# A change to a kernel

A Trainium2 kernel in raw Bass. Each change is traced through the code before it is run; then its result is given, and at the end why.

## The inputs

From the reference program:

~~~python
D_MODEL = 1024
BATCH = 1
SEQ = 1024
DEPTH = 1
CHUNK = 64
MIX_WIDTH = D_MODEL
CONV_WIDTH = MIX_WIDTH // 2
CONV_KERNEL = 31
HGRN_WIDTH = MIX_WIDTH - CONV_WIDTH
HGRN_HEAD_DIM = 128
HGRN_HEADS = HGRN_WIDTH // HGRN_HEAD_DIM
IN_WIDTH = 2 * CONV_WIDTH + 4 * HGRN_WIDTH
D_FF = -(-8 * D_MODEL // (3 * 256)) * 256
N_MOD = 6
EPS = 1e-6
kernel_name = "hymba_conformer_hgrn2_adaln_block"
_drawn_inputs = setup_inputs
def setup_inputs(seed: int = 0) -> dict:
    key = jax.random.key(seed)
    ks = jax.random.split(key, 20)
    nrm = lambda k, shape, s: jax.random.normal(k, shape, jnp.float32) * s
    gain = lambda k, shape: 1.0 + nrm(k, shape, 0.05)
    return {
        "x": nrm(ks[0], (BATCH, SEQ, D_MODEL), 1.0),
        "c": nrm(ks[1], (BATCH, D_MODEL), 1.0),
        "w_ada": nrm(ks[2], (DEPTH, D_MODEL, N_MOD * D_MODEL), D_MODEL ** -0.5),
        "b_ada": nrm(ks[3], (DEPTH, N_MOD * D_MODEL), 0.02),
        "g_pre_mix": gain(ks[4], (DEPTH, D_MODEL)),
        "g_post_mix": gain(ks[5], (DEPTH, D_MODEL)),
        "w_in": nrm(ks[6], (DEPTH, D_MODEL, IN_WIDTH), D_MODEL ** -0.5),
        "conv_w": nrm(ks[7], (DEPTH, CONV_KERNEL, CONV_WIDTH), CONV_KERNEL ** -0.5),
        "conv_b": nrm(ks[8], (DEPTH, CONV_WIDTH), 0.02),
        "conv_ln_g": gain(ks[9], (DEPTH, CONV_WIDTH)),
        "conv_ln_b": nrm(ks[10], (DEPTH, CONV_WIDTH), 0.02),
        "hgrn_lower_bounds": nrm(ks[11], (DEPTH, HGRN_WIDTH), 0.1),
        "hgrn_norm_g": gain(ks[12], (DEPTH, HGRN_HEAD_DIM)),
        "w_out": nrm(ks[13], (DEPTH, MIX_WIDTH, D_MODEL), MIX_WIDTH ** -0.5),
        "g_pre_ffn": gain(ks[14], (DEPTH, D_MODEL)),
        "g_post_ffn": gain(ks[15], (DEPTH, D_MODEL)),
        "w_ffn_in": nrm(ks[16], (DEPTH, D_MODEL, 2 * D_FF), D_MODEL ** -0.5),
        "w_ffn_out": nrm(ks[17], (DEPTH, D_FF, D_MODEL), D_FF ** -0.5),
    }
def setup_inputs(seed=0):
    import zlib
    import numpy as np
    out = dict(_drawn_inputs(seed))
    spreads = {}
    factors = {'conv_b': 6.503, 'conv_ln_g': 2.985, 'conv_ln_b': 8.0, 'hgrn_norm_g': 3.073}
    for name, (base, spread) in spreads.items():
        noise = np.random.default_rng([zlib.crc32(name.encode()), seed]).standard_normal(out[name].shape)
        drawn = base * np.exp(spread * noise) if base else spread * noise
        out[name] = __import__('jax').numpy.asarray(drawn.astype(out[name].dtype))
    for name, factor in factors.items():
        out[name] = (out[name] * factor).astype(out[name].dtype)
    return out
~~~

## The kernel

This version passes the check below. Parts that the changes do not touch are left out, as marked.

~~~python
from contextlib import ExitStack
import concourse.bass as bass
from concourse import mybir
F32 = mybir.dt.float32
F32R = mybir.dt.float32r
BF16 = mybir.dt.bfloat16
I32 = mybir.dt.int32
ALU = mybir.AluOpType
ACT = mybir.ActivationFunctionType
AX_X = mybir.AxisListType.X
ds = bass.ds
P = 128
D = 1024
S = 1024
KT = D // P
TT = S // P
HALF = 512
HALF_COLUMNS = (slice(0, HALF), slice(HALF, 2 * HALF))
QUARTERS = [slice(n * HALF // 2, (n + 1) * HALF // 2) for n in range(4)]
CHUNK = 64
TAPS = 31
HEADS = 4
# ... lines 23 to 26 left out
EPS = 1e-6
HALVES = [1, 2, 4, 8, 16, 32, 64]
RAW = 2
WS = 3
N_IN = 6 * 4
N_OUT = KT
ROW_C, ROW_BADA, ROW_GPRE1, ROWS_FIRST, ROW_GPOST1, ROW_GPRE2, ROW_GPOST2 = 0, 8, 56, 64, 64, 72, 80
ROW_CB, ROW_LNG, ROW_LNB, ROW_LB, ROW_NG, ROWS = 88, 92, 96, 100, 104, 105
CONV_KINDS = (("gate", 4), ("val", 0), ("i", 16), ("f", 12), ("q", 8))
CHUNKS = [(kind, t, base + t) for t in range(4) for kind, base in CONV_KINDS] + [("og", t, 20 + t) for t in range(4)]
SLOTS = ["VT", "VT", "DIAG", "DIAG", "S", "M"] + ["S"] * 6 + ["KDT", "KDT", "C", "C", "O", "O", "OT", "OT"]
ACT_SLOTS = ("VT", "KDT", "O", "OT")
PLACES = [1, 1, 4, 4, 7, 10, 10, 13, 16, 19, 22, 25, 28, 28, 30, 30, 33, 34, 39, 39]
PLACES_LAST = [0, 0, 3, 3, 5, 7, 7, 9, 11, 13, 15, 17, 19, 19, 21, 21, 24, 25, 30, 31]
# ... lines 41 to 48 stand in the diff
TAP_STEPS = 2 * (TAPS - len(LATE_TAPS))
TAPS_FIRST = [42, 35, 35, 42]
# ... lines 51 to 62 left out
OPERAND = [A11, A12, S3, S4, S1, A22, S2]
PRODUCT_OF = [OPERAND.index(n) for n in range(7)]
TILES = 4
# ... lines 66 to 68 left out
def weight_places():
    at = {"a0": 0, "b0": 1, "b1": 2, "a1": 3, "s1": 4, "s2": 5, "s4": 6}
    spare = 7
    made = {}
    for e in range(E0, FFT + 1):
        at["s3"] = at["b0"]
        made[e] = at
# ... lines 76 to 88 left out
class Tally:
    def __init__(self, eng, sem):
        self.eng, self.sem, self.n = eng, sem, 0
    def done(self, instruction):
        instruction.then_inc(self.sem, 1)
        self.n += 1
    def wait(self, behind=0):
        self.eng.wait_ge(self.sem, self.n - behind)
# ... lines 97 to 105 left out
    return sum(SLOTS[m] in kinds for m in range(n))
A_HEAD = slot_count(ACT_SLOTS, len(SLOTS))
# ... lines 108 to 113 stand in the diff
    w_out_d = t_in["w_out"].rearrange("l (kt p) n -> (l p) kt n", p=P)
    w_up_d = t_in["w_ffn_in"].rearrange("l (kt p) n -> (l p) kt n", p=P)
    w_down_d = t_in["w_ffn_out"].rearrange("l (f p) n -> (l p) f n", p=P)
    gg_d = nc.dram_tensor("gg_rows", (2, D), F32).ap()
    ctx = ExitStack()
    with ctx:
        def sem(name):
            return ctx.enter_context(nc.semaphore(name))
        def group(specs):
            made = []
            with ExitStack() as place:
                for name, shape, dt in specs:
                    made.append(place.enter_context(nc.sbuf_tensor(name, shape, dt)))
            return made
        def keep(name, shape, dt=F32):
            return ctx.enter_context(nc.sbuf_tensor(name, shape, dt))
        ident = keep("ident", [P, P])
        ones = keep("ones", [P, P])
# ... lines 132 to 136 left out
        vec = keep("vec", [P, ROWS])
        conv_w_col = keep("conv_w_col", [P, TAPS * CT])
        mod = keep("mod", [P, 48])
        cond = keep("cond", [P, KT])
        gs = keep("gs", [P, 2, KT])
        gg = keep("gg", [P, 2, KT])
        lb_tmp = keep("lb_tmp", [P, 4, HEADS])
        one_less_lb = keep("one_less_lb", [P, HEADS])
        ss = keep("ss", [P, 4, TT])
# ... lines 146 to 152 stand in the diff
        raw = keep("raw", [P, RAW, D])
        w_hi = keep("w_hi", [P, WS, D], F32R)
        w_lo = keep("w_lo", [P, WS, D], F32R)
        ha_hi = keep("ha_hi", [P, 4, S], F32R)
# ... lines 157 to 164 stand in the diff
            ("on", [P, TT, P], F32), ("ot", [P, HEADS, S], F32), ("y4", [P, CT, S], F32), ("og", [P, S], F32),
            ("ada", [P, 2, D], F32), ("acc", [P, D], F32), ("sg", [P, S], F32), ("u", [P, S + TAPS - 1], F32),
            ("masks_late", [P, len(HALVES), P // 2], F32), ("keys", [P, 2, HALF], F32), ("late_taps", [P, S], F32), ("late_next", [P, 2, S], F32)])
        ln_sum_, ln_sum_sq, ln_sq = sg, u[:, 0:S], ada
        wo_hi, wo_lo, x1, xs, tail_tmp = group([
            ("wo_hi", [P, N_OUT - WS, D], F32R), ("wo_lo", [P, N_OUT - WS, D], F32R), ("x1", [P, TT, D], F32),
            ("xs", [P, 4, D], F32), ("tail_tmp", [P, 2, D], F32)])
        _, early_full = group([("before_early_full", [P, 2 * (N_OUT - WS) + TT + 6, D], F32),
# ... lines 173 to 177 left out
        _, t_lo_f, _, gate = group([("before_t_lo_f", [P, TT + 2 + 6, D], F32), ("t_lo_f", [P, 3, 4, HALF], F32),
# ... lines 179 to 181 left out
        pair = [ctx.enter_context(nc.psum_tensor(f"pair{i}", [P, S], F32)) for i in range(4)]
        def bank(i):
            return pair[i // 2][:, (i % 2) * HALF:(i % 2 + 1) * HALF]
# ... lines 185 to 189 left out
        vec_turned = sem("vec_turned")
        vec_ready = sem("vec_ready")
# ... lines 192 to 204 stand in the diff
        full_act = sem("full_act")
        hi_ready = sem("hi_ready")
        h_ready = sem("h_ready")
        raw_loaded = [sem(f"raw_loaded{i}") for i in range(RAW)]
        w_split = sem("w_split")
# ... lines 210 to 355 left out
        def turn_group(g):
            return g % KT, g // KT
# ... lines 358 to 369 stand in the diff
                eng.wait_ge(s_, n)
            eng.sem_inc(passed, 1)
        block = ctx.enter_context(nc.Block())
        @block.sync
        def _(sp):
            def load(g, src, ready):
                if ready is not None:
                    apart(sp, (w_split, ready))
                sp.dma_start(raw[:, g % RAW, :] if src.shape[1] != KT else
                             raw[:, g % RAW, :].rearrange("p (kt c) -> p kt c", kt=KT), src
                             ).then_inc(raw_loaded[g % RAW], 16)
            def load_chunk(g):
                ready = g - 1 if g >= RAW else None
                if g < N_IN:
                    base = CHUNKS[g][2]
                    load(g, w_in_d[:, :, base * P:(base + 1) * P], ready)
                else:
                    n = g - N_IN
                    load(g, w_out_d[:, OUT_K[n]:OUT_K[n] + 1, :], ready)
            def load_ada(n):
# ... lines 390 to 396 left out
                t, j = divmod(n, KT)
# ... lines 398 to 420 stand in the diff
                if 0 < g < N_IN + WS - 4:
                    load_chunk(g + 4)
                for n in ada_rows(g):
                    load_ada(n + 2)
            def load_gain(call, dst):
                sp.dma_start(dst, gg_d[call:call + 1, :].to_broadcast([P, D])).then_inc(gg_loaded, 16)
# ... lines 427 to 441 left out
            def load_half(e, k):
                base = e * P + (D_FF if k[0] == "b" else 0)
                rows = slice(0, 4) if k[1] == "0" else slice(4, 8)
# ... lines 445 to 512 left out
        def _(pool):
# ... lines 514 to 554 left out
            def split_at(g):
                split(g, 16 * (g // RAW + 1), None if g < WS else g - WS + 1)
# ... lines 557 to 563 left out
            def add_late_tap(t, n):
                pool.wait_ge(late_product, len(LATE_TAPS) * t + n + 1)
                for h, cols in enumerate(HALF_COLUMNS):
                    if n > 1:
                        pool.wait_ge(late_added, LATE_SUMS * t + 2 * (n - 1) + h - 1)
                    pool.tensor_tensor(late_taps[:, cols], late_taps[:, cols], late_next[:, (n - 1) % 2, cols], ALU.add
                                       ).then_inc(late_added, 1)
            def mix_head(t):
                pool.wait_ge(act_slots, A_HEAD * (t + 1))
                pool.wait_ge(*chunk_freed(20 + t))
# ... lines 574 to 585 stand in the diff
                if g > 20:
# ... lines 587 to 726 left out
        def _(act):
            me = Tally(act, act_self)
            def root_mean_square(src, junk, col, which, count):
                me.done(act.activation(junk, src, ACT.Square, accum_out=ss[:, which, col:col + 1]))
                me.wait()
                return act.activation(rs[:, which, col:col + 1], ss[:, which, col:col + 1], ACT.Sqrt,
                                      scale=1.0 / count, bias=EPS)
            a = lambda t, n: t.rearrange("l (r c) -> (l r) c", c=P)
            act.dma_start(rows_a[ROW_C:ROW_C + KT, :], a(t_in["c"], KT)).then_inc(c_loaded, 16)
            act.dma_start(rows_a[ROW_BADA:ROW_BADA + 48, :], a(t_in["b_ada"], 48)).then_inc(first_loaded, 16)
            act.dma_start(rows_a[ROW_GPRE1:ROW_GPRE1 + KT, :], a(t_in["g_pre_mix"], KT)).then_inc(first_loaded, 16)
            for row, name, n in ((ROW_GPOST1, "g_post_mix", 8), (ROW_GPRE2, "g_pre_ffn", 8), (ROW_GPOST2, "g_post_ffn", 8),
# ... lines 739 to 741 left out
                act.dma_start(rows_a[row:row + n, :], a(t_in[name], n)).then_inc(vec_loaded, 16)
            act.dma_start(rows_b[:, :], t_in["conv_w"].rearrange("l j (t c) -> (l j t) c", c=P)).then_inc(vec_loaded, 16)
            act.wait_ge(c_turned, 1)
            act.activation(cond[:, :], bank(7)[:, 0:KT], ACT.Silu).then_inc(cond_ready, 1)
            def hi_parts(call, full, groups):
# ... lines 747 to 781 stand in the diff
                act.wait_ge(w_used, g - WS + 1)
                act.activation(w_hi[:, g % WS, :], raw[:, g % RAW, :], ACT.Copy).then_inc(hi_done, 1)
            def evacuate(g):
                kind, t, _ = CHUNKS[g]
# ... lines 786 to 797 left out
                elif kind == "f":
# ... lines 799 to 804 left out
                    act.activation(f[:, :], f[:, :], ACT.Identity, scale=one_less_lb[:, t:t + 1],
                                   bias=lb_tmp[:, 2, t:t + 1]).then_inc(fk_ready, 1)
# ... lines 807 to 879 left out
            def late_products(t, some):
                for n in some:
# ... lines 882 to 889 left out
                    act.activation(dst, u[:, j:j + S], ACT.Copy, scale=tap_weight(j, t)).then_inc(late_product, 1)
            def ln_step(piece):
                if 20 <= piece < 24:
# ... lines 893 to 898 left out
                    act.activation(ln_sq[:, t % 2, :], y4[:, t, :], ACT.Square).then_inc(ln_act, 1)
                if piece == 28:
                    act.wait_ge(ln_pe, 2)
                    act.activation(pair[2][:, :], pair[2][:, :], ACT.Ln, scale=1.0 / (CT * P), bias=EPS).then_inc(ln_act, 1)
# ... lines 903 to 909 stand in the diff
                for piece in range(0 if period else 16, 40 if period < 4 else 32):
# ... lines 911 to 931 left out
            def swish(t):
                act.wait_ge(ln_dve, CT + t + 1)
                act.activation(y4[:, t, :], y4[:, t, :], ACT.Silu, scale=vec[:, ROW_LNG + t:ROW_LNG + t + 1],
                               bias=vec[:, ROW_LNB + t:ROW_LNB + t + 1]).then_inc(ln_act, 1)
# ... lines 936 to 1031 left out
            def operands_behind(e, s):
# ... lines 1033 to 1039 left out
                first = 0 if e >= E0 else 2
                if s == first:
                    operand_high(bk, S1, u2a, (op_sum, 4 * bk + 2))
# ... lines 1043 to 1049 stand in the diff
            operand_high(0, A11, u1, u1_ready(0))
            operand_high(0, S3, s3_raw, (op_sum, 1))
# ... lines 1052 to 1086 left out
        def _(dve):
# ... lines 1088 to 1092 left out
            def other_vectors():
                dve.wait_ge(vec_turned, 2)
                me.done(dve.tensor_copy(vec[:, ROWS_FIRST:ROWS], bank(7)[:, ROWS_FIRST:ROWS]))
                me.done(dve.tensor_copy(conv_w_col[:, :], bank(7)[:, P:P + TAPS * CT]))
                me.wait()
                lbv = vec[:, ROW_LB:ROW_LB + HEADS]
                dve.tensor_tensor(lb_tmp[:, 0, :], lbv, lbv, ALU.subtract).then_inc(vec_ready, 1)
            def lower_bounds():
                dve.wait_ge(cond_ready, 2)
                me.done(dve.reciprocal(lb_tmp[:, 2, :], lb_tmp[:, 1, :]))
                me.wait()
                me.done(dve.tensor_tensor(lb_tmp[:, 3, :], lb_tmp[:, 1, :], lb_tmp[:, 2, :], ALU.mult))
                me.wait()
                me.done(dve.tensor_tensor(lb_tmp[:, 2, :], lb_tmp[:, 3, :], lb_tmp[:, 3, :], ALU.subtract))
                me.wait()
                dve.tensor_scalar(one_less_lb[:, :], lb_tmp[:, 2, :], -1.0, 1.0, ALU.mult, ALU.add).then_inc(vec_ready, 1)
            def normalise(dst, src, col, which):
# ... lines 1110 to 1195 stand in the diff
                                      ALU.subtract).then_inc(h_ready, 1)
# ... lines 1197 to 1212 stand in the diff
            dve.wait_ge(p_clear, 1)
            def gated(t):
# ... lines 1215 to 1220 left out
                dve.tensor_tensor(backwards(u[:, :], TAPS - 1 + HALF), sg[:, HALF:S].rearrange("p (i n) -> p i n", n=P),
                                  val[:, HALF:S].rearrange("p (i n) -> p i n", n=P), ALU.mult).then_inc(u_evac, 1)
# ... lines 1223 to 1376 left out
            def mix_low(n, src):
                kt = OUT_K[n]
                hi, lo = (ha_hi, ha_lo) if kt < 4 else (hb_hi, hb_lo)
# ... lines 1380 to 1391 left out
            def scaled_product(i, src, dst, count, gain=ggb):
                dve.wait_ge(tail_ss, count)
                me.done(dve.reciprocal(rs[:, 1, i:i + 1], rs[:, 1, i:i + 1]))
                me.wait()
                dve.scalar_tensor_tensor(out=dst, in0=src, scalar=rs[:, 1, i:i + 1], in1=gain[:, :],
                                         op0=ALU.mult, op1=ALU.mult).then_inc(tail_read, 1)
            def residual(i):
# ... lines 1399 to 1402 left out
                dve.wait_ge(x1_loaded[i // 2], 16)
                dve.tensor_tensor(x1[:, i, :], x1[:, i, :], tail_tmp[:, 1, :], ALU.add).then_inc(tail_done, 1)
# ... lines 1405 to 1411 stand in the diff
                if i in (4, 5):
                    modulate(1, modulated_to, range(4 * (i - 4), 4 * (i - 3)))
# ... lines 1414 to 1417 left out
            def conv_product(e):
                dve.wait_ge(gate_silu, e + 1)
                dve.wait_ge(w_used, chunk_at("U", e) + 1)
                for dst, cols in ((u2[e], slice(HALF, S)), (u1, slice(0, HALF))):
                    dve.tensor_tensor(dst[:, :], gate[:, cols], gu_pair(e, 1)[:, cols], ALU.mult).then_inc(conv_u, 1)
# ... lines 1423 to 1493 left out
            def operands_behind(e, s):
# ... lines 1495 to 1511 left out
                if s == 1:
# ... lines 1513 to 1524 stand in the diff
            dve.wait_ge(t_full, 4)
# ... lines 1526 to 1590 left out
        def _(pe):
# ... lines 1592 to 1595 left out
            pe.wait_ge(cond_ready, 1)
# ... lines 1597 to 1602 left out
            def turn_tiles(call, src, groups):
                for g in groups:
                    kt, half = turn_group(g)
                    if g >= 4:
# ... lines 1607 to 1675 stand in the diff
                for s_, (w, x) in enumerate(steps):
                    for half in range(2):
                        cols = slice(half * HALF, (half + 1) * HALF)
                        i_ = pe.matmul(dst[:, cols], w, x[:, cols], start=first and s_ == 0, stop=last and s_ == 2)
                return i_
            def project(dst, slot):
                for kt in range(KT):
                    hi, lo = (ha_hi, ha_lo) if kt < 4 else (hb_hi, hb_lo)
# ... lines 1684 to 1686 left out
            def pe_slot(t, n):
# ... lines 1688 to 1692 left out
                kind = SLOTS[n]
# ... lines 1694 to 1774 left out
            def out_tile(i, steps):
                tokens = slice(i * P, (i + 1) * P)
                for n in steps:
# ... lines 1778 to 1781 left out
                    hi, lo = (ha_hi, ha_lo) if kt < 4 else (hb_hi, hb_lo)
# ... lines 1783 to 1807 left out
                i_ = out_tile(i, range(WS))
# ... lines 1809 to 1815 stand in the diff
                w = slice(kt * P, (kt + 1) * P)
                wh, wl = w_hi[:, slot, w], w_lo[:, slot, w]
                for s_, (a, x) in enumerate([(wh, hi), (wh, lo), (wl, hi)]):
                    i_ = pe.matmul(dst[:, cols], a, x[:, kt % 4, cols], start=kt == 0 and s_ == 0,
                                   stop=kt == KT - 1 and s_ == 2)
                return i_
            def gate_up(e):
                for n in range(2):
                    g = chunk_at("GU"[n], e)
                    pe.wait_ge(w_split, g + 1)
# ... lines 1826 to 1871 left out
            def end_tile(m):
# ... lines 1873 to 1883 left out
                for n, at in enumerate((S3, A22) if i >= TILES else (A11, A12)):
                    hi, lo = op_hi[:, at, tokens], op_lo[:, at, tokens]
# ... lines 1886 to 1893 left out
            pe.wait_ge(w_split, F0 + 1)
# ... lines 1895 to 1897 left out
            pe.wait_ge(w_split, F0 + 2)
            pe.wait_ge(tail_read, TT)
            for kt in range(KT):
                if kt == 3:
                    turn_tiles(1, xs, range(8, 11))
                project_part(pair[1], (F0 + 1) % WS, kt, 0)
# ... lines 1904 to 1910 stand in the diff
                        i_.then_inc(w_used, 1)
# ... lines 1912 to 1926 left out
def kernel(**inputs):
# ... lines 1928 to 1931 left out
    def late_turns_backwards(a):
        a = np.array(a).reshape(2, 4, P, D)
        a[1] = a[1, :, ::-1].copy()
        return a.reshape(1, S, D)
    arrays, t_in = {}, {}
    for name, shape in _SHAPES:
        a = np.ascontiguousarray(inputs[name])
# ... lines 1939 to 1944 stand in the diff
    build(nc, t_in, out)
    result = run_bass_kernel_spmd(nc, [arrays], core_ids=[0])
    return late_turns_backwards(result.results[0]["out"])
~~~

## The check

Each version is built for the chip and then run in the instruction-level simulator with its race detector on. The run must end, and the outputs must be finite and agree with the reference within bounds. A version can fail by a data race, a semaphore race, a deadlock, NaN or inf, wrong values, a read of memory that it has not written, or a refusal by the build. The simulator fills memory that was never written with NaN and refuses most reads of bytes that still belong to an earlier tile. The race detector takes semaphore waits and drains, with what follows from them, as order. Queue order serves between TensorE's matmuls and transposes, except in the row-tile case below; on another engine it does not order a compute instruction's write after an earlier compute instruction's read, whatever the distance. It also counts as data races, when nothing orders them, two engines on one PSUM bank and 32-partition quadrant, reads included; two matmuls from different row tiles of one tiling mode into one bank and quadrant; and two Pool instructions in which different Q7 cores both read or both write the same 16 partitions, the cores being counted from each operand's start partition. A wait on an engine's compute instruction covers its earlier compute instructions. Most reads of SBUF or PSUM bytes last written under another tensor's name are refused, padding included.

## Change 1, to the kernel above

~~~diff
--- before.py
+++ after.py
@@ -41,8 +41,10 @@
 KEYS_FOR = {2: 4, 4: 6, 6: 7, 7: 8, 8: 9, 9: 10, 10: 11}
 U_AT = 16
 OUT_HIGH = 5
-ADA_RING = 3
-GROUPS = [(0, 0), (1, 0), (0, 1), (1, 1)] + [(kt, half) for kt in range(2, KT) for half in range(2)]
+BLOCKS = [[0], [1], [2, 3], [4, 5], [6, 7]]
+BLOCK_OF = [b for b, kts in enumerate(BLOCKS) for _ in kts]
+ROWS_ACT = 5
+H0 = KT + 1
 M_SLOT = 5
 LATE_TAPS = range(27, 31)
 LATE_SUMS = 2 * (len(LATE_TAPS) - 1)
@@ -108,6 +110,7 @@
 D_HEAD = len(SLOTS) - A_HEAD
 def build(nc, t_in, out):
     x_d = t_in["x"].rearrange("a (i p) d -> (a p) i d", p=P)
+    xt_d = t_in["xt"].rearrange("a (kt p) s -> (a p) kt s", p=P)
     out_d = out.rearrange("a (i p) d -> (a p) i d", p=P)
     w_ada_d = t_in["w_ada"].rearrange("l (kt p) n -> (l p) kt n", p=P)
     w_in_d = t_in["w_in"].rearrange("l (kt p) n -> (l p) kt n", p=P)
@@ -146,7 +149,6 @@
         rs = keep("rs", [P, 4, TT])
         ggb_r, = group([("ggb_r", [P, D], F32R)])
         ggb = keep("ggb", [P, D])
-        full0 = ggb[:, :].rearrange("p (s n) -> p s n", s=2)
         scale_bias = keep("scale_bias", [P, KT])
         raw_r, w_hi_f, w_lo_f = group([("raw_r", [P, RAW, D], F32R), ("w_hi_f", [P, WS, D], F32),
                                        ("w_lo_f", [P, WS, D], F32)])
@@ -157,8 +159,10 @@
         ha_lo = keep("ha_lo", [P, 4, S], F32R)
         hb_hi = keep("hb_hi", [P, 4, S], F32R)
         hb_lo = keep("hb_lo", [P, 4, S], F32R)
-        x0, ada0, acc0 = group([("x0", [P, TT, D], F32), ("ada0", [P, ADA_RING, KT, 2, 2 * P], F32),
-                                      ("acc0", [P, 2, 2, 4 * P], F32)])
+        x0, ada0, _, acc0, root0 = group([("x0", [P, KT, S], F32), ("ada0", [P, 2 * KT * D], F32),
+                                          ("before_acc0", [P, D + HALF], F32), ("acc0", [P, 2, 2, 4 * P], F32),
+                                          ("root0", [P, S], F32)])
+        squared = (w_hi_f[:, 2, :], w_lo_f[:, 2, :])
         qk, f, tt, vt, v, pmat, kdt, state, on, ot, y4, og, ada, acc, sg, u, masks_late, keys, late_taps, late_next = group([
             ("qk", [P, 2, S], F32), ("f", [P, S], F32), ("tt", [P, S], F32), ("vt", [P, S], F32),
             ("v", [P, TT, P], F32), ("pmat", [P, TT, P], F32), ("kdt", [P, TT, P], F32), ("state", [P, TT, P], F32),
@@ -192,13 +196,20 @@
         cond_ready = sem("cond_ready")
         x_loaded = [sem(f"x_loaded{i}") for i in range(TT)]
         x1_loaded = [sem(f"x1_loaded{i}") for i in range(4)]
-        ada0_loaded = [sem(f"ada0_loaded{i}") for i in range(KT)]
+        ada0_loaded = [sem(f"ada0_loaded{i}") for i in range(2 * len(BLOCKS))]
+        ada0_product = sem("ada0_product")
+        ada0_added = sem("ada0_added")
         acc_ready = sem("acc_ready")
-        full0_ready = sem("full0_ready")
+        sq_ready = sem("sq_ready")
+        ss_summed = sem("ss_summed")
+        root_ready = sem("root_ready")
+        x0_scaled = sem("x0_scaled")
+        h0_hi = sem("h0_hi")
+        h0_ready = sem("h0_ready")
+        first_split = sem("first_split")
         mod0_ready = sem("mod0_ready")
         mod0_summed = sem("mod0_summed")
         mod_ready = sem("mod_ready")
-        ss_ready = sem("ss_ready")
         xs_ready = sem("xs_ready")
         turned = sem("turned")
         full_ready = sem("full_ready")
@@ -358,12 +369,26 @@
         def out_pair(i):
             return pair[i + 2 if i < 2 else i % 2]
         def modulated(call, g):
-            return full_act if g % 2 else full_ready, 8 * (call - 1) + g // 2 + 1
+            return full_act if g % 2 else full_ready, g // 2 + 1
         def modulated_to(g):
             kt = g % KT
             return early_full[:, kt // 4, kt % 4, :] if g < KT else quarter_sum(kt // 4)[:, kt % 4, :]
-        def group_bank(g):
-            return bank(4 + g % 4)
+        def ada_block(b):
+            n = len(BLOCKS[b]) * P
+            first = 2 * KT * P * BLOCKS[b][0]
+            return ada0[:, first:first + 2 * KT * n].rearrange("p (j s n) -> p j s n", j=KT, s=2)
+        def ada_row(b, j):
+            return ada_block(b)[:, j, :, :].rearrange("p s n -> p (s n)")
+        def acc_of(b, n):
+            return acc0[:, b % 2, n, 0:2 * len(BLOCKS[b]) * P]
+        def rows_added(b):
+            return (ROWS_ACT - 1) * b
+        def h0_count(kt, half):
+            return half + 1 if kt == 0 else kt + 2
+        def high_of(kt):
+            return (ha_hi if kt < 4 else hb_hi)[:, kt % 4, :]
+        def low_of(kt):
+            return (ha_lo if kt < 4 else hb_lo)[:, kt % 4, :]
         passed = sem("passed")
         def apart(eng, *waits):
             for s_, n in waits:
@@ -398,23 +423,21 @@
                 sp.dma_start(ada[:, n % 2, :], w_ada_d[:, j, (t + 2) * D:(t + 3) * D]).then_inc(ada_loaded[n % 2], 16)
             columns = w_ada_d[:, :, 0:2 * D].rearrange("p j (s n) -> p j s n", s=2)
             def load_block(b):
-                if b >= ADA_RING:
-                    sp.wait_ge(acc_ready, b - ADA_RING + 1)
+                first, n = BLOCKS[b][0] * P, len(BLOCKS[b]) * P
                 for q in range(4):
                     rows, s_ = slice(q // 2 * 4, q // 2 * 4 + 4), q % 2
-                    sp.dma_start(ada0[:, b % ADA_RING, rows, s_, :], columns[:, rows, s_, b * 2 * P:(b + 1) * 2 * P]
+                    sp.dma_start(ada_block(b)[:, rows, s_, :], columns[:, rows, s_, first:first + n]
                                  ).then_inc(ada0_loaded[2 * b + q // 2], 16)
             load_block(0)
-            for i in range(TT):
-                if i == 4:
-                    for g in range(RAW):
-                        load_chunk(g)
-                sp.dma_start(x0[:, i, :], x_d[:, i, :]).then_inc(x_loaded[i], 16)
-            for b in range(1, 4):
+            for i in range(KT):
+                sp.dma_start(x0[:, i, :], xt_d[:, i, :]).then_inc(x_loaded[i], 16)
+            for g in range(RAW):
+                load_chunk(g)
+            for b in range(1, len(BLOCKS)):
                 load_block(b)
             for g in range(RAW, 5):
                 load_chunk(g)
-            sp.wait_ge(h_ready, 16)
+            sp.wait_ge(h0_ready, H0)
             load_ada(0)
             load_ada(1)
             for g in range(N_IN):
@@ -574,12 +597,28 @@
                 for cols in QUARTERS:
                     i_ = pool.tensor_tensor(ot[:, t, cols], ot[:, t, cols], og[:, cols], ALU.mult)
                 i_.then_inc(mix_ready, 1)
-            for g in range(2):
-                split_at(g)
-            pool.wait_ge(acc_ready, KT // 2)
+            def split_quarter(g, q):
+                pool.wait_ge(raw_loaded[g], 16)
+                cols = QUARTERS[q] if q < 4 else None
+                hi, lo, src = w_hi[:, g, cols], w_lo[:, g, cols], raw[:, g, cols]
+                me.done(pool.tensor_copy(hi, src))
+                me.wait()
+                pool.tensor_tensor(lo, src, hi, ALU.subtract).then_inc(w_split if q == 3 else first_split, 1)
+            def add_rows(b):
+                made = ROWS_ACT * (b - 1)
+                for n, (to, by) in enumerate(((0, 1), (2, 3), (0, 4), (0, 2))):
+                    pool.wait_ge(ada0_product, made + max(to, by) + 1)
+                    if n > 1:
+                        pool.wait_ge(ada0_added, rows_added(b - 1) + n)
+                    pool.tensor_tensor(ada_row(b, to), ada_row(b, to), ada_row(b, by), ALU.add).then_inc(ada0_added, 1)
+            for b in range(1, len(BLOCKS)):
+                for g in range(2):
+                    split_quarter(g, b - 1)
+                add_rows(b)
+            pool.wait_ge(acc_ready, len(BLOCKS))
             split_at(2)
+            pool.wait_ge(h0_ready, H0)
             mask_late()
-            pool.wait_ge(h_ready, 16)
             me.wait()
             pool.memset(pmat[:, :, :], 0.0).then_inc(p_clear, 1)
             for g in range(N_IN):
@@ -747,35 +786,52 @@
                 for g in groups:
                     kt, half = turn_group(g)
                     if g % 2:
-                        act.wait_ge(turned, 16 * call + g + 1)
+                        act.wait_ge(turned, g + 1)
                         if g > 1:
-                            act.wait_ge(h_ready, 16 * call + g - 1)
+                            act.wait_ge(h_ready, g - 1)
                         act.activation(full(g), bank(4 * call + g % 4), ACT.Identity, scale=gs[:, call, kt:kt + 1],
                                        bias=mod[:, 24 * call + kt:24 * call + kt + 1]).then_inc(full_act, 1)
                     act.wait_ge(*modulated(call, g))
                     dst = (ha_hi if kt < 4 else hb_hi)[:, kt % 4, half * HALF:(half + 1) * HALF]
                     act.activation(dst, full(g), ACT.Copy).then_inc(hi_ready, 1)
-            def squares(tiles):
-                for i in tiles:
-                    act.wait_ge(x_loaded[i], 16)
-                    root_mean_square(x0[:, i, :], w_hi[:, 2, :], i, 0, D).then_inc(ss_ready, 1)
-            def full_and_high(g):
-                kt, half = GROUPS[g]
-                act.wait_ge(turned, g + 1)
-                if g >= 2:
-                    act.wait_ge(h_ready, g - 1)
-                act.activation(full0[:, g % 2, :], group_bank(g), ACT.Identity, scale=gs[:, 0, kt:kt + 1],
-                               bias=mod[:, kt:kt + 1]).then_inc(full0_ready, 1)
-                act.wait_ge(full0_ready, g + 1)
-                dst = (ha_hi if kt < 4 else hb_hi)[:, kt % 4, half * HALF:(half + 1) * HALF]
-                act.activation(dst, full0[:, g % 2, :], ACT.Copy).then_inc(hi_ready, 1)
-            squares(range(TT))
-            for g in range(16):
-                full_and_high(g)
-                if g == 3:
-                    act.wait_ge(vec_ready, 2)
-                    act.activation(lb_tmp[:, 1, :], lb_tmp[:, 0, :], ACT.Exp).then_inc(cond_ready, 1)
-                    act.preload_act_table_set("sigmoid_and_others")
+            act.preload_act_table_set("natural_log_exp_and_others")
+            for kt in range(KT):
+                act.wait_ge(x_loaded[kt], 16)
+                if kt >= 2:
+                    act.wait_ge(ss_summed, kt - 1)
+                act.activation(squared[kt % 2], x0[:, kt, :], ACT.Square).then_inc(sq_ready, 1)
+            act.wait_ge(ss_summed, KT)
+            for cols in HALF_COLUMNS:
+                me.done(act.activation(pair[2][:, cols], pair[2][:, cols], ACT.Ln, scale=1.0 / D, bias=EPS))
+            for n, cols in enumerate(HALF_COLUMNS):
+                me.wait(behind=1 - n)
+                act.activation(root0[:, cols], pair[2][:, cols], ACT.Exp, scale=-0.5).then_inc(root_ready, 1)
+            def row_products(b):
+                for j in range(ROWS_ACT):
+                    act.wait_ge(ada0_loaded[2 * b + j // 4], 32)
+                    act.activation(ada_row(b, j), ada_row(b, j), ACT.Copy, scale=cond[:, j:j + 1]
+                                   ).then_inc(ada0_product, 1)
+            def first_high(kt, cols, scaled):
+                act.wait_ge(x0_scaled, scaled)
+                act.activation(high_of(kt)[:, cols], x0[:, kt, cols], ACT.Identity, bias=mod[:, kt:kt + 1]
+                               ).then_inc(h0_hi, 1)
+            def whole_high(kt):
+                first_high(kt, slice(0, S), kt + 2)
+            act.wait_ge(vec_ready, 2)
+            act.activation(lb_tmp[:, 1, :], lb_tmp[:, 0, :], ACT.Exp).then_inc(cond_ready, 1)
+            for half, cols in enumerate(HALF_COLUMNS):
+                first_high(0, cols, half + 1)
+            row_products(1)
+            act.preload_act_table_set("sigmoid_and_others")
+            row_products(2)
+            whole_high(1)
+            whole_high(2)
+            row_products(3)
+            whole_high(3)
+            whole_high(4)
+            row_products(4)
+            for kt in range(5, KT):
+                whole_high(kt)
             act.wait_ge(vec_ready, 3)
             def high(g):
                 act.wait_ge(raw_loaded[g % RAW], 16 * (g // RAW + 1))
@@ -903,7 +959,7 @@
                     act.wait_ge(ln_act, CT + 1)
                     act.activation(pair[2][:, :], pair[2][:, :], ACT.Exp, scale=-0.5).then_inc(ln_act, 1)
                     act.preload_act_table_set("silu_and_others")
-            act.wait_ge(h_ready, 16)
+            act.wait_ge(h0_ready, H0)
             evacuate(0)
             high(WS)
             for period in range(5):
@@ -1043,7 +1099,7 @@
                     operand_high(bk, S4, u1, (op_sum, 4 * bk + 4))
                 if s == first + 1:
                     operand_high(bk, S2, s3_raw, (op_sum, 4 * bk + 3))
-            act.wait_ge(h_ready, 32)
+            act.wait_ge(h_ready, 16)
             silu_gate(0)
             act.wait_ge(x1_stored, 16 * TT)
             token_high(3, quarter_sum(1), t_hi[:, 0, :, :])
@@ -1110,86 +1166,88 @@
                 me.done(dve.reciprocal(rs[:, which, col:col + 1], rs[:, which, col:col + 1]))
                 me.wait()
                 return dve.tensor_scalar(dst, src, rs[:, which, col:col + 1], None, ALU.mult)
-            def sum_rows(b, rows):
-                for j in rows:
-                    src = ada0[:, b % ADA_RING, j, :, :].rearrange("p s n -> p (s n)")
-                    dst = acc0[:, b % 2, j % 2, :]
+            def sum_first():
+                for j in range(KT):
                     if j % 4 == 0:
-                        dve.wait_ge(ada0_loaded[2 * b + j // 4], 32)
+                        dve.wait_ge(ada0_loaded[j // 4], 32)
                     if j < 2:
-                        i_ = dve.tensor_scalar(dst, src, cond[:, j:j + 1], None, ALU.mult)
+                        i_ = dve.tensor_scalar(acc_of(0, j), ada_row(0, j), cond[:, j:j + 1], None, ALU.mult)
                     else:
                         me.wait(behind=1)
-                        i_ = dve.scalar_tensor_tensor(out=dst, in0=src, scalar=cond[:, j:j + 1], in1=dst,
-                                                      op0=ALU.mult, op1=ALU.add)
+                        i_ = dve.scalar_tensor_tensor(out=acc_of(0, j % 2), in0=ada_row(0, j), scalar=cond[:, j:j + 1],
+                                                      in1=acc_of(0, j % 2), op0=ALU.mult, op1=ALU.add)
                     me.done(i_)
-                if rows[-1] == KT - 1:
-                    me.wait()
-                    dve.tensor_tensor(acc0[:, b % 2, 0, :], acc0[:, b % 2, 0, :], acc0[:, b % 2, 1, :], ALU.add
-                                      ).then_inc(acc_ready, 1)
+                me.wait()
+                dve.tensor_tensor(acc_of(0, 0), acc_of(0, 0), acc_of(0, 1), ALU.add).then_inc(acc_ready, 1)
+            def sum_block(b):
+                dve.wait_ge(ada0_loaded[2 * b + 1], 32)
+                dve.wait_ge(ada0_added, rows_added(b))
+                for j in range(ROWS_ACT, KT):
+                    before = ada_row(b, 0)
+                    if j > ROWS_ACT:
+                        me.wait()
+                        before = acc_of(b, 0)
+                    i_ = dve.scalar_tensor_tensor(out=acc_of(b, 0), in0=ada_row(b, j), scalar=cond[:, j:j + 1],
+                                                  in1=before, op0=ALU.mult, op1=ALU.add)
+                    if j < KT - 1:
+                        me.done(i_)
+                i_.then_inc(acc_ready, 1)
             def scale_shift(kt):
                 dve.wait_ge(mod0_summed, kt + 1)
-                sums = bank(4 + 2 * (kt % 2))
+                sums = bank(6)[:, 2 * kt:2 * kt + 2]
                 dve.scalar_tensor_tensor(out=gs[:, 0, kt:kt + 1], in0=sums[:, 1:2], scalar=scale_bias[:, kt:kt + 1],
-                                         in1=vec[:, ROW_GPRE1 + kt:ROW_GPRE1 + kt + 1], op0=ALU.add, op1=ALU.mult)
+                                         in1=vec[:, ROW_GPRE1 + kt:ROW_GPRE1 + kt + 1], op0=ALU.add, op1=ALU.mult
+                                         ).then_inc(mod0_ready, 1)
                 dve.tensor_tensor(mod[:, kt:kt + 1], sums[:, 0:1], vec[:, ROW_BADA + kt:ROW_BADA + kt + 1], ALU.add
                                   ).then_inc(mod0_ready, 1)
-            def low_half(g):
-                kt, half = GROUPS[g]
-                dve.wait_ge(hi_ready, g + 1)
-                cols = slice(half * HALF, (half + 1) * HALF)
-                hi, lo = (ha_hi, ha_lo) if kt < 4 else (hb_hi, hb_lo)
-                dve.tensor_tensor(lo[:, kt % 4, cols], full0[:, g % 2, :], hi[:, kt % 4, cols], ALU.subtract
-                                  ).then_inc(h_ready, 1)
-            def normalise_x(i):
-                dve.wait_ge(ss_ready, i + 1)
-                normalise(x0[:, i, :], x0[:, i, :], i, 0).then_inc(xs_ready, 1)
+            def scale_x(kt, cols=slice(0, S)):
+                dve.wait_ge(mod0_ready, 2 * kt + 2)
+                dve.scalar_tensor_tensor(out=x0[:, kt, cols], in0=x0[:, kt, cols], scalar=gs[:, 0, kt:kt + 1],
+                                         in1=root0[:, cols], op0=ALU.mult, op1=ALU.mult).then_inc(x0_scaled, 1)
+            def first_low(kt, cols=slice(0, S), highs=None):
+                dve.wait_ge(h0_hi, highs or kt + 2)
+                dve.scalar_tensor_tensor(out=low_of(kt)[:, cols], in0=x0[:, kt, cols], scalar=mod[:, kt:kt + 1],
+                                         in1=high_of(kt)[:, cols], op0=ALU.add, op1=ALU.subtract).then_inc(h0_ready, 1)
             dve.wait_ge(consts_ready, 2)
             dve.wait_ge(cond_ready, 1)
-            sum_rows(0, range(KT))
-            for i in range(4):
-                normalise_x(i)
+            sum_first()
             scale_shift(0)
+            other_vectors()
+            for half, cols in enumerate(HALF_COLUMNS):
+                dve.wait_ge(root_ready, half + 1)
+                scale_x(0, cols)
+            for half, cols in enumerate(HALF_COLUMNS):
+                first_low(0, cols, half + 1)
+            sum_block(1)
             scale_shift(1)
-            normalise_x(4)
-            other_vectors()
-            for i in range(5, TT):
-                normalise_x(i)
-            low_half(0)
-            low_half(1)
-            sum_rows(1, range(2))
-            low_half(2)
-            sum_rows(1, range(2, 4))
-            low_half(3)
-            sum_rows(1, range(4, KT))
-            sum_rows(2, range(2))
+            scale_x(1)
+            first_low(1)
+            sum_block(2)
             scale_shift(2)
+            scale_x(2)
             scale_shift(3)
-            sum_rows(2, range(2, 6))
-            low_half(4)
-            sum_rows(2, range(6, KT))
-            low_half(5)
-            sum_rows(3, range(2))
-            low_half(6)
+            scale_x(3)
+            first_low(2)
+            sum_block(3)
+            first_low(3)
             scale_shift(4)
-            sum_rows(3, range(2, 4))
-            low_half(7)
+            scale_x(4)
             scale_shift(5)
-            sum_rows(3, range(4, 6))
-            low_half(8)
-            sum_rows(3, range(6, KT))
-            low_half(9)
-            low_half(10)
+            scale_x(5)
+            first_low(4)
+            sum_block(4)
+            first_low(5)
             scale_shift(6)
-            low_half(11)
+            scale_x(6)
             scale_shift(7)
-            for g in range(12, 16):
-                low_half(g)
+            scale_x(7)
+            first_low(6)
+            first_low(7)
             lower_bounds()
             def modulate(call, full, groups):
                 def lo(g):
                     kt, half = turn_group(g)
-                    dve.wait_ge(hi_ready, 16 * call + g + 1)
+                    dve.wait_ge(hi_ready, g + 1)
                     cols = slice(half * HALF, (half + 1) * HALF)
                     hi = (ha_hi if kt < 4 else hb_hi)[:, kt % 4, cols]
                     dve.tensor_tensor((ha_lo if kt < 4 else hb_lo)[:, kt % 4, cols], full(g), hi,
@@ -1197,16 +1255,16 @@
                 for g in groups:
                     kt, half = turn_group(g)
                     if g % 2 == 0:
-                        dve.wait_ge(turned, 16 * call + g + 1)
+                        dve.wait_ge(turned, g + 1)
                         if g >= 2:
-                            dve.wait_ge(h_ready, 16 * call + g - 1)
+                            dve.wait_ge(h_ready, g - 1)
                         dve.tensor_scalar(full(g), bank(4 * call + g % 4), gs[:, call, kt:kt + 1],
                                           mod[:, 24 * call + kt:24 * call + kt + 1], ALU.mult, ALU.add
                                           ).then_inc(full_ready, 1)
                     if g > groups[0]:
                         lo(g - 1)
                 lo(groups[-1])
-            dve.wait_ge(h_ready, 16)
+            dve.wait_ge(h0_ready, H0)
             me.done(dve.memset(u[:, 0:TAPS - 1], 0.0))
             me.wait()
             dve.wait_ge(consts_ready, 3)
@@ -1405,7 +1463,7 @@
             def next_norm(i):
                 dve.wait_ge(x1_ss, i + 1)
                 if i >= 4:
-                    dve.wait_ge(turned, 16 + 8)
+                    dve.wait_ge(turned, 8)
                 normalise(xs[:, i % 4, :], x1[:, i, :], i, 3).then_inc(xs_ready, 1)
             for i in range(TT):
                 residual(i)
@@ -1513,12 +1571,12 @@
                     operand_low(bk, S1, u2a)
                 if s == 2:
                     operand_low(bk, S4, u1)
-            dve.wait_ge(h_ready, 32)
+            dve.wait_ge(h_ready, 16)
             difference(quarter_sum(3), quarter_sum(0), early_full[:, 0, :, :])
             difference(quarter_sum(0), quarter_sum(1), quarter_sum(0))
             dve.wait_ge(t_full, 1)
             difference(quarter_sum(1), quarter_sum(1), quarter_sum(3))
-            dve.wait_ge(turned, 32)
+            dve.wait_ge(turned, 16)
             dve.wait_ge(t_full, 3)
             difference(t_lo_f[:, 2, :, :], early_full[:, 1, :, :], quarter_sum(1))
             conv_product(0)
@@ -1607,69 +1665,64 @@
                         pe.wait_ge(*modulated(call, g - 4))
                     for i in range(4):
                         tile = 4 * half + i
-                        pe.wait_ge(xs_ready, TT * call + tile + 1)
+                        pe.wait_ge(xs_ready, tile + 1)
                         i_ = pe.transpose(bank(4 * call + g % 4)[:, i * P:(i + 1) * P],
                                           src[:, tile % src.shape[1], kt * P:(kt + 1) * P], ident[:, :])
                     i_.then_inc(turned, 1)
             def mod_sums(kt):
-                pe.wait_ge(acc_ready, kt // 2 + 1)
-                if kt >= 2:
-                    pe.wait_ge(full0_ready, 2 * kt - 3)
+                b = BLOCK_OF[kt]
+                pe.wait_ge(acc_ready, b + 1)
                 for s_ in range(2):
-                    first = s_ * 2 * P + kt % 2 * P
-                    i_ = pe.matmul(bank(4 + 2 * (kt % 2))[:, s_:s_ + 1], acc0[:, kt // 2 % 2, 0, first:first + P],
+                    first = (s_ * len(BLOCKS[b]) + kt - BLOCKS[b][0]) * P
+                    i_ = pe.matmul(bank(6)[:, 2 * kt + s_:2 * kt + s_ + 1], acc0[:, b % 2, 0, first:first + P],
                                    ones[:, 0:1], start=True, stop=True)
                 i_.then_inc(mod0_summed, 1)
-            def turn_x(g):
-                kt, half = GROUPS[g]
-                if half == 0:
-                    pe.wait_ge(mod0_ready, kt + 1)
-                if g >= 4:
-                    pe.wait_ge(full0_ready, g - 3)
-                for i in range(4):
-                    pe.wait_ge(xs_ready, 4 * half + i + 1)
-                    i_ = pe.transpose(group_bank(g)[:, i * P:(i + 1) * P], x0[:, 4 * half + i, kt * P:(kt + 1) * P],
-                                      ident[:, :])
-                i_.then_inc(turned, 1)
-            def project_group(g):
-                kt, half = GROUPS[g]
-                cols = slice(half * HALF, (half + 1) * HALF)
+            def square_sums(kt):
+                pe.wait_ge(sq_ready, kt + 1)
+                for cols in HALF_COLUMNS:
+                    i_ = pe.matmul(pair[2][:, cols], ones[:, :], squared[kt % 2][:, cols], start=kt == 0, stop=kt == KT - 1)
+                i_.then_inc(ss_summed, 1)
+            def project_group(kt, halves):
                 w = slice(kt * P, (kt + 1) * P)
-                hi, lo = (ha_hi, ha_lo) if kt < 4 else (hb_hi, hb_lo)
-                pe.wait_ge(h_ready, g + 1)
                 for n in range(2):
-                    if g == 0:
-                        pe.wait_ge(w_split, n + 1)
-                    for s_, (a, b) in enumerate([(w_hi, hi), (w_hi, lo), (w_lo, hi)]):
-                        i_ = pe.matmul(pair[n][:, cols], a[:, n, w], b[:, kt % 4, cols], start=kt == 0 and s_ == 0,
-                                       stop=kt == KT - 1 and s_ == 2)
-                    if g == 2 * KT - 1:
+                    if kt % 2 == 0 and halves[0] == 0:
+                        if kt < 6:
+                            pe.wait_ge(first_split, kt + n + 1)
+                        else:
+                            pe.wait_ge(w_split, n + 1)
+                    for s_, (a, x) in enumerate([(w_hi, high_of(kt)), (w_hi, low_of(kt)), (w_lo, high_of(kt))]):
+                        for half in halves:
+                            cols = HALF_COLUMNS[half]
+                            i_ = pe.matmul(pair[n][:, cols], a[:, n, w], x[:, cols], start=kt == 0 and s_ == 0,
+                                           stop=kt == KT - 1 and s_ == 2)
+                    if kt == KT - 1:
                         i_.then_inc(w_used, 1)
+            for kt in range(4):
+                square_sums(kt)
             mod_sums(0)
-            mod_sums(1)
-            turn_x(0)
-            turn_x(1)
+            for kt in range(4, 6):
+                square_sums(kt)
             pe.wait_ge(vec_loaded, 16 * VEC_LOADS)
             pe.wait_ge(vec_ready, 1)
             pe.transpose(bank(7)[:, 0:ROWS], rows_a[:, :], ident[0:ROWS, 0:ROWS])
             pe.transpose(bank(7)[:, P:P + TAPS * CT], rows_b[:, :], ident[0:TAPS * CT, 0:TAPS * CT]).then_inc(vec_turned, 1)
-            turn_x(2)
-            pe.wait_ge(vec_ready, 2)
-            turn_x(3)
-            for g in range(3):
-                project_group(g)
+            for kt in range(6, KT):
+                square_sums(kt)
+            for half in range(2):
+                pe.wait_ge(h0_ready, half + 1)
+                project_group(0, (half,))
+            mod_sums(1)
             mod_sums(2)
             mod_sums(3)
-            project_group(3)
-            turn_x(4)
-            turn_x(5)
-            turn_x(6)
-            for g in range(4, 16):
-                project_group(g)
-                if g % 2 == 0 and g // 2 + 2 < KT:
-                    mod_sums(g // 2 + 2)
-                if g + 3 < 16:
-                    turn_x(g + 3)
+            for kt in range(1, KT):
+                if kt == 3:
+                    mod_sums(4)
+                    mod_sums(5)
+                if kt == 5:
+                    mod_sums(6)
+                    mod_sums(7)
+                pe.wait_ge(h0_ready, h0_count(kt, 1))
+                project_group(kt, (0, 1))
             def split_product(dst, slot, w_cols, x_hi, x_lo, first, last):
                 wh, wl = w_hi[:, slot, w_cols], w_lo[:, slot, w_cols]
                 steps = [(wh, x_hi), (wh, x_lo), (wl, x_hi)]
@@ -1809,7 +1862,7 @@
             i_.then_inc(ring_free, 1)
             for i in (TT - 2, TT - 1):
                 out_tile(i, range(WS, N_OUT)).then_inc(w_used, 1)
-            pe.wait_ge(h_ready, 16 + 8)
+            pe.wait_ge(h_ready, 8)
             def project_part(dst, slot, kt, half):
                 cols = slice(half * HALF, (half + 1) * HALF)
                 hi, lo = (ha_hi, ha_lo) if kt < 4 else (hb_hi, hb_lo)
@@ -1904,7 +1957,7 @@
                 if kt % 4 == 3:
                     turn_tiles(1, xs, [11 + kt // 4])
             for kt in range(KT):
-                pe.wait_ge(h_ready, 16 + 8 + kt + 1)
+                pe.wait_ge(h_ready, 8 + kt + 1)
                 for n in range(2):
                     i_ = project_part(pair[n], (F0 + n) % WS, kt, 1)
                     if kt == KT - 1:
@@ -1939,6 +1992,8 @@
         assert a.shape == shape, (name, a.shape)
         if name == "x":
             a = late_turns_backwards(a)
+            arrays["in_xt"] = np.ascontiguousarray(a.transpose(0, 2, 1))
+            t_in["xt"] = nc.dram_tensor("in_xt", (1, D, S), F32, kind="ExternalInput").ap()
         arrays[f"in_{name}"] = a
         t_in[name] = nc.dram_tensor(f"in_{name}", a.shape, mybir.dt.from_np(a.dtype), kind="ExternalInput").ap()
     out = nc.dram_tensor("out", (1, S, D), F32, kind="ExternalOutput").ap()
~~~

### Trace

1. The hunks, in the order of the diff.
 - Constants: `ADA_RING` and `GROUPS` go; `BLOCKS`, `BLOCK_OF`, `ROWS_ACT = 5` and `H0 = KT + 1` = 9 come.
 - `xt_d` is a new DRAM input, x transposed.
 - `full0` goes. `x0` becomes [P, KT, S], `ada0` flat with 16384 floats, `acc0` stays 8 KiB after a 6 KiB gap, and `root0` is new. `squared` is slot 2 of `w_hi_f` and `w_lo_f`.
 - Semaphores: `full0_ready` and `ss_ready` go; `ada0_product`, `ada0_added`, `sq_ready`, `ss_summed`, `root_ready`, `x0_scaled`, `h0_hi`, `h0_ready` and `first_split` come.
 - Helpers: `ada_block`, `ada_row`, `acc_of`, `rows_added`, `h0_count`, `high_of`, `low_of`.
 - SP loads transposed x and five blocks. Pool splits by quarters and adds rows. ACT does squares, Ln/Exp, row products and high parts. DVE does sums, scaling and low parts.
 - PE: `mod_sums` moves to `bank(6)`, columns `2 * kt`; `square_sums` uses `pair[2]` (banks 4, 5); `project_group` takes a kt.
 - Later counts on `h_ready`, `turned` and `xs_ready` drop by the first call's 16, 16 and 8.
 - The host adds `in_xt`.

2. Space. x0 32 + ada0 64 + gap 6 + acc0 8 + root0 4 = 114 KiB. The second group is qk 8, eight buffers of 4 (f to on) 32, ot 16, y4 16, og 4, ada 8, acc 4, sg 4, u about 4.1, masks_late 1.75, keys 4, late_taps 4, late_next 8, about 113.9 KiB. Growth over that neighbour is about 0.1 KiB. No overflow shows.

3. Block indexing. Block b starts at `2 * KT * P * BLOCKS[b][0]`: 0, 2048, 4096, 8192, 12288. The last has n = 256 and 2·8·256 = 4096 floats, ending at 16384. `acc_of` is 256 or 512 wide, inside acc0's 512. Each `ada0_loaded[2 * b + q // 2]` receives two DMAs, 32, which is the value waited for. Closed.

4. Does the Pool tree sum rows safely? For b = 1, row 0 += row 1 needs product 2; row 2 += row 3 needs 4; row 0 += row 4 needs 5 and `ada0_added` ≥ 2; row 0 += row 2 needs `ada0_added` ≥ 3. DVE then waits `rows_added(1)` = 4. For b = 4 the base is 12 and DVE waits 16. Rows 5 to 7 are added raw by DVE with `cond` as scalar. All eight rows are covered once.

5. Are the weight quarters ready when PE reads them? Pool produces `first_split` 1, 2 for quarter 0, then 3, 4 and 5, 6; quarter 3 gives `w_split` 1, 2. PE at kt = 0, 2, 4 waits `kt + n + 1` = 1/2, 3/4, 5/6, and at kt = 6 waits `w_split` 1/2. A quarter is 256 columns, two kt. `load_chunk(2)` reuses raw slot 0 after `w_split` ≥ 1, whose increment comes last in chunk 0. Closed.

6. Slot 2 of the weights: ACT writes `squared`, and PE reads it under the same name. ACT waits `ss_summed` ≥ kt − 1 before reusing a half. Pool's `split_at(2)` follows `acc_ready` ≥ 5, and DVE reaches that only after `root_ready`, which follows `ss_summed` ≥ 8. Ordered.

7. Squares in PSUM. PE accumulates in banks 4 and 5, start at kt 0, stop at kt 7. ACT applies Ln after `ss_summed` ≥ 8, then Exp behind `me.wait(behind=1 - n)`. No later PE access to `pair[2]` is printed before the projection period. 1/D·sum with Exp(−0.5·Ln) is the reciprocal root mean square.

8. Scaling and the low part. `x0_scaled` counts 1, 2 for kt 0, then kt + 2. `h0_hi` counts the same way, `h0_ready` too, ending at 9 = H0. High is x0 + mod on ACT, and low is x0 + mod − high on DVE. `scale_x` waits `mod0_ready` ≥ 2·kt + 2, which covers both gs and mod. Values agree.

9. Deadlock? DVE's `scale_shift(2)` needs `mod_sums(2)`, which needs `acc_ready` 3, set by `sum_block(2)` before it. PE's `mod_sums(4)` sits behind project kt 2 (`h0_ready` 4, from `first_low(2)`), which DVE issues before `sum_block(3)`. `mod_sums(6)` sits behind kt 4 (`h0_ready` 6, `first_low(4)`), issued before `sum_block(4)`. `row_products(4)` sits behind `whole_high(4)`, needing `x0_scaled` 6, from `scale_x(4)`. No cycle in the printed lines.

10. acc0 reuse. `sum_block(2)` rewrites slot 0 after `scale_shift(0)` waited `mod0_summed` 1; `sum_block(3)` rewrites slot 1 after the wait for 2; `sum_block(4)` rewrites slot 0 after the wait for 4. Ordered.

11. Bank 6. PE writes `bank(6)[:, 2 * kt + s_:2 * kt + s_ + 1]` for every kt, all 128 partitions. DVE reads `sums = bank(6)[:, 2 * kt:2 * kt + 2]`. Can PE write for kt + 1 while DVE reads for kt?
 - kt 0 → 1: `mod_sums(1)` waits `acc_ready` ≥ 2, from `sum_block(1)`, issued on DVE after `scale_shift(0)`. The wait covers the earlier read. Ordered.
 - kt 1 → 2: `mod_sums(2)` waits `acc_ready` ≥ 3, after `scale_shift(1)`. Ordered.
 - kt 2 → 3: `BLOCK_OF[2]` and `BLOCK_OF[3]` are both 2, so `mod_sums(3)` waits for the same `acc_ready` ≥ 3, already met. PE calls `mod_sums(2)` then `mod_sums(3)` with nothing between. DVE's `scale_shift(2)` waits only `mod0_summed` ≥ 3, which `mod_sums(2)` raises, then reads columns 4 and 5 of bank 6. PE may be writing columns 6 and 7 of bank 6 then.

12. Could another wait order that pair? The removed `mod_sums` had `pe.wait_ge(full0_ready, 2 * kt - 3)` and put odd kt into a different bank: `bank(4 + 2 * (kt % 2))`. Both are gone. `scale_shift(2)` never waits for `mod0_summed` 4; `scale_shift(3)` does, but comes after the reads. `mod_sums(3)` never waits for `mod0_ready`. The order is absent both ways. The same holds for 4/5 and 6/7.

13. Disjoint columns do not help: the Trainium skill's PSUM page says TensorE writing and VectorE reading one bank and quadrant collide even at different addresses, and asks for semaphores by bank. The check counts it as a data race.

14. The later hunks subtract 16 from `h_ready` and `turned`, and 8 from `xs_ready`, matching the first-call increments that these semaphores no longer get. `ada` and `u` overlay ada0 but are written after `h0_ready` ≥ 9, which follows every DVE, ACT and Pool access to it. `mask_late` waits for it too.

15. Weighing: arithmetic, counts and reuse close; the unordered pair in steps 11 and 12 does not, and exists on every schedule as a missing edge. It is met early, when PE issues `mod_sums(3)`. The forecast is a data race on PSUM bank 6 between PE's `mod_sums(3)` and DVE's `scale_shift(2)`.

Verdict before the run: it fails with a data race (chance of passing: 6 in 100).

### Result

The version failed with a data race.

~~~text
PsumBankConflict: PSUM bank conflict (core 0): DVE READ(pair3) and the earlier PE WRITE(pair3) both use PSUM bank 6, partitions 0-31, and nothing orders them: the earlier instruction is PE instruction #40 and engine DVE is only synchronized with PE instructions through #38.
Prior Instruction I-6574 :  PE Matmult out=[dt.float32@pair3_set+7:[[1024, 128], [1, 1]]] in=[dt.float32@ones_set:[[128, 128], [1, 1]], dt.float32@acc0_set+384:[[2048, 128], [1, 128]]] start_tensor_calc=True stop_tensor_calc=True tile_size=(128, 128) tile_position=(0, 0)  update:S[mod0_summed]++1
Current Instruction I-4065 : DVE TensorScalarPtr wait:S[mod0_summed]>=3 out=[dt.float32@gs_set+2:[[16, 128], [1, 1]]] in=[dt.float32@pair3_set+5:[[1024, 128], [1, 1]], dt.float32@scale_bias_set+2:[[8, 128], [1, 1]], dt.float32@vec_set+58:[[105, 128], [1, 1]]] op0=AluOpType.add reverse0=False op1=AluOpType.mult reverse1=False apply_transpose=False is_tensor_scalar_addr=False is_scalar_tensor_tensor=True is_tensor_tensor_scan=False negate_second_output=False  update:S[mod0_ready]++1
~~~

## Trying a fix

Steps 11 and 12 found it: PE #40, I-6574, is `mod_sums(3)`; DVE's I-4065, `scale_shift(2)`, waits only for `mod0_summed` 3. A repair must put each block's last write before its first read, for 4/5 and 6/7 too; the DVE wait covers all three pairs.

~~~diff
--- before.py
+++ after.py
@@ -1194,5 +1194,5 @@
                 i_.then_inc(acc_ready, 1)
             def scale_shift(kt):
-                dve.wait_ge(mod0_summed, kt + 1)
+                dve.wait_ge(mod0_summed, BLOCKS[BLOCK_OF[kt]][-1] + 1)
                 sums = bank(6)[:, 2 * kt:2 * kt + 2]
                 dve.scalar_tensor_tensor(out=gs[:, 0, kt:kt + 1], in0=sums[:, 1:2], scalar=scale_bias[:, kt:kt + 1],
~~~

The waits become 1, 2, 4, 4, 6, 6, 8, 8, so both sums of a block land before DVE reads bank 6. The next block's sums follow `acc_ready`, raised after those reads. PE issues each pair of sums with no DVE reply needed between them, so no deadlock appears, and no count or space changes. What remains is a second fault in later or left-out lines that this stop hid. Chance of passing: 84 in 100.

The patched version passed the check.

The run confirms that waiting for the block's last sum closes the order on bank 6 for all three pairs, and that no other fault follows in the simulator; the patched version was not run on a chip. The patch cures the fault. The statement above that a repair must put each block's last write before its first read is too strict: holding the second sums on PE until DVE has read the first, or giving the two sums of a pair different banks that are free by then, would also remove the conflict. The patch gives up one overlap: DVE can no longer read the sums of kt 2, 4 or 6 while PE makes those of kt 3, 5 or 7. The rest of the change stands.

## Why change 1 failed

The deciding rule stands in the check and on the Trainium skill's PSUM page: accesses of two engines are kept apart by bank and 32-partition quadrant. Before the change, neighbouring kt used banks 4 and 6 by turns, so the second sums of a pair went to the bank that DVE was not reading.

On a chip the fault would do harm if the accesses overlapped: the page reports a `PSUM_COLLISION` error and wrong read data.

The trace in hindsight. Steps 11 to 13 decided it, and they hold.

The failing run settles the missing order for kt 2 and 3 alone. The passing run of the patched version has all three pairs in order, but it does not show separately that 4/5 and 6/7 would have failed. Steps 7 and 14 leaned on left-out lines for later users of the banks and overlaid buffers; the passing run covers those.

To carry over. When per-step PSUM results are packed into columns of one bank on the same 32-partition quadrants, check for each consecutive pair of writes whether something makes the second wait for the other engine's read of the first, or the read wait for both writes; if a shared block lets both writes issue together, disjoint columns do not prevent the conflict.
